# A change to a kernel

A Trainium2 kernel in Tile. Each change is traced through the code before it is run; then its result is given, and at the end why.

## The inputs

From the reference program:

~~~python
D_MODEL = 1024
BATCH = 1
SEQ = 256
DEPTH = 1
ATT_HEADS = 8
ATT_HEAD_DIM = 128
ATT_WIDTH = ATT_HEADS * ATT_HEAD_DIM
MOBA_BLOCK = 256
MOBA_TOPK = 3
Q_CHUNK = 128
ROPE_THETA = 500000.0
ROPE_DIM = ATT_HEAD_DIM // 4
GDN_HEADS = 8
GDN_KDIM = 128
GDN_VDIM = 128
GDN_KWIDTH = GDN_HEADS * GDN_KDIM
GDN_VWIDTH = GDN_HEADS * GDN_VDIM
CONV_WIDTH = 4
GDN_CHUNK = 64
EPS = 1e-6
NEG = -1e30
IN_SPLITS = [ATT_WIDTH, ATT_WIDTH, ATT_WIDTH, ATT_WIDTH,
             GDN_KWIDTH, GDN_KWIDTH, GDN_VWIDTH, GDN_VWIDTH,
             GDN_HEADS, GDN_HEADS,
             D_MODEL, D_MODEL]
IN_COLS = int(sum(IN_SPLITS))
IN_OFFSETS = [int(o) for o in np.cumsum(IN_SPLITS)[:-1]]
PLE_DIM = 256
MLA_HEADS = 8
MLA_NOPE_DIM = 64
MLA_ROPE_DIM = 32
MLA_V_DIM = 64
Q_LORA_RANK = 384
KV_LORA_RANK = 256
SB_HEADS = 8
SB_HEAD_DIM = 64
MLA_WIDTH = MLA_HEADS * MLA_V_DIM
SB_WIDTH = SB_HEADS * SB_HEAD_DIM
MIX_WIDTH = MLA_WIDTH + SB_WIDTH
ROPE_THETA_2 = 10000.0
Q_BLOCK = 128
def setup_inputs(seed=0):
    out = dict(first_inputs(seed))
    for name, value in second_inputs(seed + 1).items():
        if name != "x":
            out[name + "_2"] = value
    return out
def setup_inputs(seed=0):
    import zlib
    import numpy as np
    out = dict(_drawn_inputs(seed))
    spreads = {}
    factors = {'b_router_2': 2.797, 'b_gu_2': 8.0, 'b_dn_2': 8.0, 'g_ple_2': 22.497}
    for name, (base, spread) in spreads.items():
        noise = np.random.default_rng([zlib.crc32(name.encode()), seed]).standard_normal(out[name].shape)
        drawn = base * np.exp(spread * noise) if base else spread * noise
        out[name] = __import__('jax').numpy.asarray(drawn.astype(out[name].dtype))
    for name, factor in factors.items():
        out[name] = (out[name] * factor).astype(out[name].dtype)
    return out
~~~

## The kernel

This version passes the check below. Parts that the changes do not touch are left out, as marked.

~~~python
from contextlib import ExitStack
import concourse.bass as bass
import concourse.tile as tile
from concourse import mybir
from concourse._compat import with_exitstack
F32 = mybir.dt.float32
F32R = mybir.dt.float32r
I32 = mybir.dt.int32
U32 = mybir.dt.uint32
AF = mybir.ActivationFunctionType
ALU = mybir.AluOpType
AX = mybir.AxisListType
P = 128
S = 256
D = 1024
# ... lines 16 to 18 left out
def _consts():
# ... lines 20 to 31 left out
    for s in LEVELS:
        even = np.array([j for j in range(P) if (j // s) % 2 == 0])[None, :]
        lv.append((r // s == even // s + 1))
# ... lines 35 to 43 left out
    cols["iota"] = np.broadcast_to(c[:, :64], (P, 64))
    cols["fold"] = (r % 64) == np.arange(64)[None, :]
    cols["nhalf"] = np.full((P, 16), -0.5)
    off, at = {}, 0
# ... lines 48 to 54 left out
def tile_net(ctx: ExitStack, tc: tile.TileContext, a: dict, dbg=None):
    nc = tc.nc
    V, A, G, T, SY = nc.vector, nc.scalar, nc.gpsimd, nc.tensor, nc.sync
    dbg = dbg or {}
    cst = ctx.enter_context(tc.tile_pool(name="cst", bufs=1))
    st = ctx.enter_context(tc.tile_pool(name="st", bufs=1))
# ... lines 61 to 67 left out
    RAW, HL = 3, 2
    raws = [(st, RAW)]
    count = [0]
    def load(src, kc, n, pool=None):
        if pool is None:
            i = count[0] % sum(n_ for _, n_ in raws)
            count[0] += 1
            pool, nb = raws[0] if i < raws[0][1] else raws[1]
        else:
            pool, nb = pool
        raw = pool.tile([P, 2048], F32, name="raw", bufs=nb)
        SY.dma_start(raw[:, :kc * n].rearrange("p (k n) -> p k n", k=kc), src.rearrange("(k p) n -> p k n", p=P))
        return raw
    def piece(src, kc, n, raw=None):
        if raw is None:
            raw = load(src, kc, n)
        hi = st.tile([P, 2048], F32R, name="whi", bufs=HL)
        lo = st.tile([P, 2048], F32R, name="wlo", bufs=HL)
        m = kc * n
        split(hi[:, :m], lo[:, :m], raw[:, :m])
        v = lambda t: t[:, :m].rearrange("p (k n) -> p k n", k=kc)
        return v(hi), v(lo)
    def proj_rows(pp, w, W, xh, xl, evac):
        pcs = []
        for i in range(4):
            nh, k0 = i // 2, (i % 2) * 4
            src = W[k0 * P:(k0 + 4) * P, nh * 512:(nh + 1) * 512]
            if i < 2:
                hi, lo = piece(src, 4, 512)
                pcs.append([(hi[:, k], lo[:, k]) for k in range(4)])
            else:
                raw = load(src, 4, 512)
                pcs.append([])
                for q in range(2):
                    h_ = w.tile([P, 2, 512], F32R, name="w4")
                    l_ = w.tile([P, 2, 512], F32R, name="w4")
                    split(h_, l_, raw[:, q * 1024:(q + 1) * 1024].rearrange("p (k n) -> p k n", k=2))
                    pcs[-1] += [(h_[:, k], l_[:, k]) for k in range(2)]
        for t in range(2):
            ts = slice(t * P, (t + 1) * P)
            for nh in range(2):
                ps = pp.tile([P, 512], F32, name="pm")
                for k in range(8):
                    hi, lo = pcs[2 * nh + k // 4][k % 4]
                    T.matmul(ps, xh[:, k, ts], hi, start=k == 0, stop=False)
                    T.matmul(ps, xh[:, k, ts], lo, start=False, stop=False)
                    T.matmul(ps, xl[:, k, ts], hi, start=False, stop=k == 7)
                evac(t, nh, ps)
    def proj_tok_g(pp, w, xh, xl, nk, n, evac):
        ps = [pp.tile([P, 512], F32, name="pm") for _ in range(2)]
        step = min(nk, 2048 // n)
        for k0 in range(0, nk, step):
            kc = min(step, nk - k0)
            hi, lo = piece(w[k0 * P:(k0 + kc) * P], kc, n)
            for t in range(2):
                ts = slice(t * P, (t + 1) * P)
                for k in range(kc):
                    first, last = k0 + k == 0, k0 + k == nk - 1
                    T.matmul(ps[t][:, :n], xh[:, k0 + k, ts], hi[:, k], start=first, stop=False)
                    T.matmul(ps[t][:, :n], xh[:, k0 + k, ts], lo[:, k], start=False, stop=False)
                    T.matmul(ps[t][:, :n], xl[:, k0 + k, ts], hi[:, k], start=False, stop=last)
                    yield 3 * n / 2400.0
        for t in range(2):
            evac(t, ps[t][:, :n])
        yield 0.0
    def proj_T_g(pp, w, xh, xl, nk, evac):
        ps = [pp.tile([P, 512], F32, name="pm") for _ in range(2)]
        for k0 in range(0, nk, 4):
            hi, lo = piece(w[k0 * P:(k0 + 4) * P], 4, 512)
            for b in range(2):
                for j in range(2):
                    ns = slice((2 * b + j) * P, (2 * b + j + 1) * P)
                    o = ps[b][:, j * 256:(j + 1) * 256]
                    for k in range(4):
                        first = k0 + k == 0 and j == 0
                        last = k0 + k == nk - 1 and j == 1
                        T.matmul(o, hi[:, k, ns], xh[:, k0 + k], start=first, stop=False)
                        T.matmul(o, hi[:, k, ns], xl[:, k0 + k], start=False, stop=False)
                        T.matmul(o, lo[:, k, ns], xh[:, k0 + k], start=False, stop=last)
                    yield 1.3
        for b in range(2):
            evac(b, ps[b].rearrange("p (j t) -> p j t", j=2))
        yield 0.0
    def drain(g):
        for _ in g:
            pass
    def proj_tok(*x):
        drain(proj_tok_g(*x))
    def proj_T(*x):
        drain(proj_T_g(*x))
    def together(fill, gens, per=2.5):
        gens = list(gens)
        while True:
            alive = []
            for g in gens:
                for r in g:
                    alive.append(g)
                    break
            gens = alive
            t = 0.0
            while fill is not None and (t < per or not gens):
                r = next(fill, None)
                if r is None:
                    fill = None
                elif isinstance(r, float):
                    t += r
                else:
                    gens.append(r)
            if fill is None and not gens:
                return
    class Pool:
        def __init__(self, pool, **bufs):
            self.pool, self.bufs = pool, bufs
        def tile(self, shape, dt, name):
            return self.pool.tile(shape, dt, name=name, bufs=self.bufs[name])
    class Pair:
        def __init__(self, w):
            self.t = [w.tile([P, 4, S], F32R, name="w4") for _ in range(2)]
        def __getitem__(self, key):
            _, c, sl = key if len(key) == 3 else (*key, slice(None))
            return self.t[c // 4][:, c % 4, sl]
        def part(self, c0, n, sl=slice(None)):
            assert c0 // 4 == (c0 + n - 1) // 4
            return self.t[c0 // 4][:, c0 % 4:c0 % 4 + n, sl]
    class View:
        def __init__(self, pair, c0):
            self.p, self.c0 = pair, c0
        def __getitem__(self, key):
            return self.p[(key[0], key[1] + self.c0) + tuple(key[2:])]
    def rsqrt(ss, n, scale, eps, name):
        t = sm.tile([P, 16], F32, name="rs_t")
        r = sm.tile([P, 16], F32, name=name)
        V.tensor_scalar(t[:, :n], ss, scale, eps, ALU.mult, ALU.add)
        G.tensor_tensor(r[:, :n], t[:, :n], cc("nhalf")[:, :n], ALU.pow)
        return r
    def transpose(out, in_):
        k = in_.shape[0]
        T.transpose(out, in_, ident[:k, :k])
    def bc(ap, n):
        return ap[:, :, None].broadcast_to([ap.shape[0], ap.shape[1], n])
    def bm(ap, n):
        return ap[:, None, :].broadcast_to([ap.shape[0], n, ap.shape[1]])
    def split(hi, lo, src):
        A.copy(hi, src)
        V.tensor_sub(lo, src, hi.bitcast(F32))
    rows = [("pre_norm_w", 8), ("conv_w", 96), ("gdn_norm_w", 1), ("g_cq_2", 3), ("g_ckv_2", 2),
            ("g_out_mla_2", 4), ("g_out_sb_2", 4), ("g_attn_2", 8)]
    at, voff = 0, {}
    vr = cst.tile([P, P], F32, name="vrow0")
    for n, k in rows:
        voff[n] = at
        src = a[n]
        src = src.rearrange("o t (c p) -> (o t c) p", p=P) if n == "conv_w" else src.rearrange("o (c p) -> (o c) p", p=P)
        SY.dma_start(vr[at:at + k], src)
        at += k
    nrow = at
    vr2 = cst.tile([8, P], F32, name="vrow1")
    SY.dma_start(vr2, a["g_ple_2"].rearrange("o (c p) -> (o c) p", p=P))
    vT = cst.tile([P, 136], F32, name="vT")
    def vec(n, i=0):
        o = 128 if n == "g_ple_2" else voff[n]
        return vT[:, o + i:o + i + 1]
    def vecs(n, i, k):
        o = 128 if n == "g_ple_2" else voff[n]
        return vT[:, o + i:o + i + k]
    hres = cst.tile([P, 2, D], F32, name="hres")
    def norm_T(wk, pm, x, gname, xh, xl):
        for t in range(2):
            ss = sm.tile([P, 1], F32, name="n_ss")
            u = wk.tile([P, D], F32, name="w4")
            A.activation(u, x[:, t], AF.Square, accum_out=ss)
            r = rsqrt(ss, 1, 1.0 / D, EPS, "n_r")
            V.tensor_scalar(u, x[:, t], r[:, :1], None, ALU.mult)
            for b in range(2):
                ps = pm.tile([P, 4, P], F32, name="pm")
# ... lines 243 to 246 left out
                ts = slice(t * P, (t + 1) * P)
                split(xh.part(4 * b, 4, ts), xl.part(4 * b, 4, ts), uT)
    def softmax_T(wk, pm, heads, qT, kT, scale, normalise, res):
# ... lines 250 to 252 left out
        for t in range(2):
            pr = (p0, p1)[t]
            kn = (t + 1) * P
            per = 4 // (t + 1)
            ssum = sm.tile([P, 4], F32, name="sf_s")
            mx = sm.tile([P, 4], F32, name="sf_m")
            for b in range(t + 1):
                ps = pm.tile([P, per, kn], F32, name="pm")
                for j in range(per):
                    h = heads[b * per + j]
                    T.matmul(ps[:, j], qT(h)[:, t * P:(t + 1) * P], kT(h)[:, :kn], start=True, stop=True)
                V.tensor_tensor(pr[:, b * per:(b + 1) * per, :kn], ps, bm(cc("cneg")[:, 256 - kn:], per), ALU.add)
# ... lines 265 to 267 left out
            for j in range(4):
                A.activation(pr[:, j, :kn], pr[:, j, :kn], AF.Exp, bias=mx[:, j:j + 1], scale=scale,
# ... lines 270 to 274 left out
        PT = []
        dst = [wk.tile([P, 4, P], F32, name="w2") for _ in range(3)]
        for i, (pr, k0) in enumerate(((p0, 0), (p1, 0), (p1, P))):
            ps = pm.tile([P, 4, P], F32, name="pm")
            for j in range(4):
                transpose(ps[:, j], pr[:, j, k0:k0 + P])
            A.copy(dst[i], ps)
            PT.append(dst[i])
            yield 0.0
        res.append((PT, rsum))
    def rope(wk, dst, src, cos2, sin2, nh):
        t1 = sm.tile([P, 8, 32], F32, name="rp1", bufs=2)[:, :nh]
        t2 = sm.tile([P, 8, 32], F32, name="rp2", bufs=2)[:, :nh]
        V.tensor_tensor(t1, src, bm(cos2, nh), ALU.mult)
        V.tensor_tensor(t2[:, :, 0:16], src[:, :, 16:32], bm(sin2[:, 0:16], nh), ALU.mult)
        V.tensor_tensor(t2[:, :, 16:32], src[:, :, 0:16], bm(sin2[:, 16:32], nh), ALU.mult)
# ... lines 291 to 299 left out
    V.tensor_tensor(ang, bc(posf, 16), bm(cc("inv2"), 2), ALU.mult)
# ... lines 301 to 321 left out
    with ExitStack() as c1:
        wk = c1.enter_context(tc.tile_pool(name="wk", bufs=1))
        pp = c1.enter_context(tc.tile_pool(name="pp", bufs=4, space=bass.MemoryType.PSUM))
        pm = c1.enter_context(tc.tile_pool(name="ps", bufs=4, space=bass.MemoryType.PSUM))
# ... lines 326 to 330 left out
        ps = pm.tile([P, 256], F32, name="pm")
# ... lines 332 to 360 left out
        A.activation(sp, sp, AF.Exp, scale=-1.0)
        A.activation(sp, sp, AF.Ln, bias=1.0)
        V.scalar_tensor_tensor(gg, gg, 0.0, sp, ALU.max, ALU.add)
        V.scalar_tensor_tensor(gg, gg, -1.0, bm(ea, 2), ALU.mult, ALU.mult)
        ps = pm.tile([P, 4, 8], F32, name="pm")
# ... lines 366 to 374 left out
        def conv_half(hh, res):
            for i in range(3):
                cv = w.tile([P, 4, S], F32, name="w4")
                def ev(b, ps, i=i, cv=cv):
                    xpad = wk.tile([P, 2, 260], F32, name="xpad", bufs=2)
                    V.memset(xpad[:, :, 0:3], 0.0)
                    A.copy(xpad[:, :, 3:259], ps)
# ... lines 382 to 394 left out
                res.append(cv)
        oTb = [None, None]
        def four(f):
            ps = pm.tile([P, 4, P], F32, name="pm")
# ... lines 399 to 403 left out
        def gdn_half(hh, cq, ck, cv):
            hs = slice(hh * 4, hh * 4 + 4)
            KQ = [w.tile([P, 4, 2, P], F32, name="w4") for _ in range(2)]
# ... lines 407 to 410 left out
            for t in range(2):
                ts = slice(t * P, (t + 1) * P)
# ... lines 413 to 418 left out
                V.tensor_tensor(dm, dm, bm(uinc, 4), ALU.mult)
                yield 0.0
                tk = {}
                for nm, src, sc in (("q", cq, P ** -0.5), ("k", ck, None)):
                    dst = tk[nm] = w.tile([P, 4, P], F32, name="w2")
                    ps = four(lambda j, o: transpose(o, src[:, j, ts]))
# ... lines 425 to 434 left out
                V.tensor_tensor(kb, tk["k"], bc(bet[:, t, hs], P), ALU.mult)
                if t == 0:
                    V.tensor_tensor(kdec, tk["k"], bc(kdf[:, hs], P), ALU.mult)
                ps = four(lambda j, o: transpose(o, cv[:, j, ts]))
                V.tensor_tensor(vb[:, t], ps, bc(hbet[:, t, hs], P), ALU.mult)
                yield 0.0
                for src, dst in ((tk["k"], KT[:, :, ts]), (kb, KQ[t][:, :, 0]), (tk["q"], KQ[t][:, :, 1])):
                    ps = four(lambda j, o: transpose(o, src[:, j]))
                    A.copy(dst, ps)
# ... lines 444 to 446 left out
                    ps = pm.tile([P, 2, 2, P], F32, name="pm")
# ... lines 448 to 451 left out
                MT.append(mq[:, :, 0])
                QK.append(mq[:, :, 1])
                tt = w.tile([P, 4, P], F32, name="w2")
                V.tensor_tensor(tt, MT[t], bm(cc("nm1t"), 4), ALU.mult)
                V.tensor_tensor(tt, tt, bm(ident, 4), ALU.add)
# ... lines 457 to 459 left out
                A.copy(tn, ps)
                TT.append(tt)
                Ts.append(tn)
                yield 0.0
            for li, s in enumerate(LEVELS):
                ev = [Ts[t].rearrange("p h (b o s) -> p h b o s", o=2, s=s)[:, :, :, 0] for t in range(2)]
                ys, pss = [], []
                for t in range(2):
                    ps = pm.tile([P, 4, 64], F32, name="pm")
# ... lines 469 to 471 left out
                    V.tensor_tensor(y, ps, bm(cc("levels")[:, li * 64:(li + 1) * 64], 4), ALU.mult)
                    ys.append(y)
                yield 0.0
                for t in range(2):
                    ps = pm.tile([P, 4, 64], F32, name="pm")
                    for j in range(4):
                        T.matmul(ps[:, j], TT[t][:, j], ys[t][:, j], start=True, stop=True)
                    V.tensor_tensor(ev[t], ev[t], ps.rearrange("p h (b s) -> p h b s", s=s), ALU.subtract)
                yield 0.0
                for t in range(2):
                    ps = four(lambda j, o: transpose(o, Ts[t][:, j]))
                    tt = w.tile([P, 4, P], F32, name="w2")
                    A.copy(tt, ps)
                    TT[t] = tt
                yield 0.0
            vn = [w.tile([P, 4, P], F32, name="w2") for _ in range(2)]
            st_ = w.tile([P, 4, P], F32, name="w2")
            ps = heads4(lambda j: TT[0][:, j], lambda j: vb[:, 0, j])
            A.copy(vn[0], ps)
            yield 0.0
            ps = heads4(lambda j: kdec[:, j], lambda j: vn[0][:, j])
            A.copy(st_, ps)
# ... lines 494 to 496 left out
            A.copy(o[:, 0], ps)
# ... lines 498 to 504 left out
            A.copy(vn[1], ps)
            ps = heads4(lambda j: KQ[1][:, j, 1], lambda j: st_[:, j])
            V.tensor_tensor(o[:, 1], ps, bc(expG[:, 1, hs], P), ALU.mult)
# ... lines 508 to 525 left out
        def attn_proj(hh, tok):
            for i, nm in enumerate("qkv"):
                z = w.tile([P, 2, 4, P], F32, name="w4")
                def ev(t, ps, z=z, nm=nm):
                    p3 = ps.rearrange("p (h d) -> p h d", h=4)
                    A.copy(z[:, t], p3)
# ... lines 532 to 537 left out
        def attn_half(hh, tok):
            qk = {}
            for nm in "qk":
                d = w.tile([P, 4, S], F32, name="w4")
                for t in range(2):
                    ps = four(lambda j, o: transpose(o, tok[nm][:, t, j]))
                    A.copy(d[:, :, t * P:(t + 1) * P], ps)
                qk[nm] = d
                yield 0.0
            res = []
            yield from softmax_T(w, pm, range(4), lambda h: qk["q"][:, h], lambda h: qk["k"][:, h], P ** -0.5, True, res)
            PT, _ = res[0]
# ... lines 550 to 555 left out
            ps = pm.tile([P, 4, P], F32, name="pm")
# ... lines 557 to 561 left out
        def z_half(base, hh, res):
# ... lines 563 to 568 left out
            res.append(sz)
        def gate_half(br, hh, res):
# ... lines 571 to 575 left out
            res.append(gt)
        sza, szb, gates = [], [], []
        def fill():
# ... lines 579 to 595 left out
        together(fill(), [])
# ... lines 597 to 599 left out
        mg = [w.tile([P, 4, S], F32, name="w4") for _ in range(2)]
        for br, (sz, wn) in enumerate(((sza, "w_branch_a"), (szb, "w_branch_b"))):
# ... lines 602 to 621 left out
        pnw = w.tile([P, D], F32, name="w4")
        SY.dma_start(pnw, a["post_norm_w"].broadcast_to([P, D]))
        oo = [w.tile([P, D], F32, name="w4") for _ in range(2)]
        ssq = sm.tile([P, 2, 2], F32, name="po_ss")
        def ev(t, nh, ps):
            o = oo[t][:, nh * 512:nh * 512 + 512]
            A.copy(o, ps)
# ... lines 629 to 634 left out
            r = rsqrt(s1, 1, 1.0 / D, EPS, "n_r")
# ... lines 636 to 642 left out
    pv = keep.tile([P, 2, D], F32, name="pv")
    mh, ml = Pair(keep), Pair(keep)
    with ExitStack() as c2:
        wk = c2.enter_context(tc.tile_pool(name="wk2", bufs=1))
        pp = c2.enter_context(tc.tile_pool(name="pp2", bufs=4, space=bass.MemoryType.PSUM))
        pm = c2.enter_context(tc.tile_pool(name="ps2", bufs=4, space=bass.MemoryType.PSUM))
# ... lines 649 to 659 left out
        qtok = [w.tile([P, 8, 96], F32, name="w4") for _ in range(2)]
        ktok = [w.tile([P, 8, 96], F32, name="w4") for _ in range(2)]
# ... lines 662 to 664 left out
        def latent(src, n, c0_, gname):
            for t in range(2):
                ts = slice(t * P, (t + 1) * P)
# ... lines 668 to 672 left out
                A.activation(sq[:, :n], src[:, t, :n], AF.Square, accum_out=ss)
                r = rsqrt(ss, 1, 1.0 / n, EPS, "n_r")
                V.tensor_scalar(sq[:, :n], src[:, t, :n], r[:, :1], None, ALU.mult)
                yield 0.0
                m = n // P
                ps = pm.tile([P, 4, P], F32, name="pm")
# ... lines 679 to 684 left out
        def lora(g):
            def ev(t, ps):
                p3 = ps.rearrange("p (h d) -> p h d", h=4)
                q3 = qtok[t][:, 4 * g:4 * g + 4]
                A.copy(q3[:, :, 0:64], p3[:, :, 0:64])
                rope(w, q3[:, :, 64:96], p3[:, :, 64:96], c2f[:, t], s2f[:, t], 4)
            yield from proj_tok_g(pp, a["w_uq_2"][0][:, g * 384:(g + 1) * 384], lh, ll, 3, 384, ev)
            def ev2(t, ps):
                p3 = ps.rearrange("p (h d) -> p h d", h=4)
                A.copy(ktok[t][:, 4 * g:4 * g + 4, 0:64], p3[:, :, 0:64])
                A.copy(vm[:, t, 4 * g:4 * g + 4], p3[:, :, 64:128])
            yield from proj_tok_g(pp, a["w_ukv_2"][0][:, g * 512:(g + 1) * 512], View(lh, 4), View(ll, 4), 2, 512, ev2)
        def mla(g):
            qT = w.tile([P, 4, S], F32, name="w4")
            kT = w.tile([P, 4, S], F32, name="w4")
            for src, dst in ((qtok, qT), (ktok, kT)):
                for t in range(2):
                    ps = pm.tile([P, 4, P], F32, name="pm")
                    for j in range(4):
                        transpose(ps[:96, j], src[t][:, 4 * g + j])
                    A.copy(dst[:96, :, t * P:(t + 1) * P], ps[:96])
                yield 0.0
            res = []
            yield from softmax_T(w, pm, range(4), lambda h: qT[:96, h], lambda h: kT[:96, h], 96 ** -0.5, False, res)
            PT, rsum = res[0]
            for t in range(2):
                ps = pm.tile([P, 4, 64], F32, name="pm")
# ... lines 712 to 717 left out
        def stick(g, qsT, ksT, vs):
# ... lines 719 to 723 left out
            for par in range(2):
                rs = slice(64 * par, 64 * par + 64)
                z0 = pm.tile([P, 2, S], F32, name="pm")
                z1 = pm.tile([P, 2, P], F32, name="pm")
# ... lines 728 to 730 left out
                hs = slice(2 * par, 2 * par + 2)
                for z, sp, ls in ((z0, sp0[:, hs], ls0[:, hs]), (z1, sp1[:, hs], ls1[:, hs])):
# ... lines 733 to 737 left out
                    parts.append((sp, ls, zz))
                yield 0.0
            for ls in (ls0, ls1):
                A.activation(ls, ls, AF.Ln, bias=1.0)
# ... lines 742 to 744 left out
            V.tensor_tensor(sp0[:, :, 0:P], sp0[:, :, 0:P], bm(ustr, 4), ALU.mult)
            V.tensor_tensor(sp1, sp1, bm(ustr, 4), ALU.mult)
            yield 0.0
            for b in range(2):
                ps = pm.tile([P, 2, S], F32, name="pm")
# ... lines 750 to 754 left out
            ps = pm.tile([P, 4, P], F32, name="pm")
# ... lines 756 to 759 left out
            V.tensor_tensor(ls0[:, :, 0:P], ls0[:, :, 0:P], bm(ustr, 4), ALU.mult)
            V.tensor_tensor(ls1, ls1, bm(ustr, 4), ALU.mult)
            yield 0.0
            for t in range(2):
                ps = pm.tile([P, 4, 64], F32, name="pm")
                for j in range(4):
                    hs = slice((4 * g + j) * 64, (4 * g + j) * 64 + 64)
                    i = 2 * (j % 2) + j // 2
                    T.matmul(ps[:, j], ls0[:, i, t * P:(t + 1) * P], vs[:, 0, hs], start=True, stop=t == 0)
                    if t:
                        T.matmul(ps[:, j], ls1[:, i], vs[:, 1, hs], start=False, stop=True)
                A.copy(osb[:, t, 4 * g:4 * g + 4], ps)
                yield 0.0
        def fill2():
            yield from proj_tok_g(pp, w_in2[:, 0:384], xh, xl, 8, 384, lambda t, ps: A.copy(cq[:, t], ps))
            yield latent(cq, 384, 0, "g_cq_2")
            yield from proj_tok_g(pp, w_in2[:, 384:672], xh, xl, 8, 288, lambda t, ps: A.copy(ckv[:, t], ps))
# ... lines 777 to 780 left out
            yield from proj_T_g(pp, w_in2[:, 672:1184], xh, xl, 8, lambda b, ps: A.copy(qsT[:, 2 * b:2 * b + 2], ps))
            yield from lora(0)
            yield mla(0)
            yield from proj_T_g(pp, w_in2[:, 1184:1696], xh, xl, 8, lambda b, ps: A.copy(ksT[:, 2 * b:2 * b + 2], ps))
            yield from lora(1)
            yield mla(1)
            yield from proj_tok_g(pp, w_in2[:, 1696:2208], xh, xl, 8, 512, lambda t, ps: A.copy(vs[:, t], ps))
# ... lines 788 to 792 left out
            ps = pm.tile([P, 2, 2, P], F32, name="pm")
# ... lines 794 to 800 left out
            for nh in range(2):
                yield from proj_tok_g(pp, a["w_ple_proj_2"][0][:, nh * 512:nh * 512 + 512], qh, ql, 2, 512,
                                      lambda t, ps, nh=nh: A.copy(pv[:, t, nh * 512:nh * 512 + 512], ps))
        together(fill2(), [])
        for t in range(2):
            ts = slice(t * P, (t + 1) * P)
            for src, c0_, gname in ((om, 0, "g_out_mla_2"), (osb, 4, "g_out_sb_2")):
                sf = src[:, t].rearrange("p h d -> p (h d)")
# ... lines 809 to 813 left out
                ps = pm.tile([P, 4, P], F32, name="pm")
# ... lines 815 to 819 left out
    raw2 = ctx.enter_context(tc.tile_pool(name="raw2", bufs=1))
    raws.append((raw2, 5))
# ... lines 822 to 833 left out
    with ExitStack() as c3:
# ... lines 835 to 847 left out
        uh = [keep.tile([P, D], F32R, name="w4") for _ in range(2)]
        ul = [keep.tile([P, D], F32R, name="w4") for _ in range(2)]
        iota = cc("iota")
        iota32 = iota[:, 0:32]
        iota16 = iota[:, 0:16]
        with ExitStack() as c4:
            wk = c4.enter_context(tc.tile_pool(name="wk3", bufs=1))
# ... lines 855 to 859 left out
            gmo = wk.tile([P, D], F32, name="gmo")
            SY.dma_start(gmo, a["g_moe_2"].broadcast_to([P, D]))
            m8 = [wk.tile([P, 8], F32, name="m8", bufs=2) for _ in range(2)]
            lgs = []
            us = []
            for t in range(2):
                u = wk.tile([P, D], F32, name="u", bufs=2)
# ... lines 867 to 869 left out
                r = rsqrt(ss, 1, 1.0 / D, EPS, "n_r")
                for b in range(2):
                    hs = slice(b * 512, b * 512 + 512)
                    V.scalar_tensor_tensor(u[:, hs], hres[:, t, hs], r[:, :1], gmo[:, hs], ALU.mult, ALU.mult)
                    ps = pm.tile([P, 4, P], F32, name="pm")
                    for j in range(4):
                        transpose(ps[:, j], u[:, (4 * b + j) * P:(4 * b + j + 1) * P])
                    A.copy(uT[:, 4 * b:4 * b + 4], ps)
                lg = wk.tile([P, NE], F32, name="lg", bufs=2)
                ps = pm.tile([P, NE], F32, name="pm")
                for k in range(8):
                    T.matmul(ps, uT[:, k], wr[:, k], start=k == 0, stop=k == 7)
                V.tensor_tensor(lg, ps, brt, ALU.add)
                i8 = wk.tile([P, 8], U32, name="i8", bufs=2)
                f8 = wk.tile([P, 8], F32, name="f8", bufs=2)
                V.max(m8[t], lg)
                V.max_index(i8, m8[t], lg)
                V.tensor_copy(f8, i8)
                V.tensor_scalar(sel[:, t], iota32, f8[:, 0:1], None, ALU.is_equal)
                for k in range(1, 4):
                    V.scalar_tensor_tensor(sel[:, t], iota32, f8[:, k:k + 1], sel[:, t], ALU.is_equal, ALU.add)
                lgs.append(lg)
                us.append(u)
                split(uh[t], ul[t], u)
            ps = pm.tile([P, 3, NE], F32, name="pm")
            T.matmul(ps[:, 0], ustr, sel[:, 0], start=True, stop=True)
            T.matmul(ps[:, 1], ones, sel[:, 0], start=True, stop=False)
            T.matmul(ps[:, 1], ustr, sel[:, 1], start=False, stop=True)
            T.matmul(ps[:, 2], ones, sel[:, 0], start=True, stop=False)
            T.matmul(ps[:, 2], ones, sel[:, 1], start=False, stop=True)
            V.scalar_tensor_tensor(selp, ps[:, 0:2], 1.0, sel, ALU.add, ALU.mult)
            V.tensor_scalar(vm_, selp, -1.0, None, ALU.add)
            cnt = wk.tile([P, NE], F32, name="cnt")
            V.tensor_copy(cnt, ps[:, 2])
            for t in range(2):
                nm = wk.tile([P, 1], F32, name="nm", bufs=2)
                lg = lgs[t]
                V.tensor_scalar(nm, m8[t][:, 0:1], -1.0, None, ALU.mult)
                A.activation(lg, lg, AF.Exp, bias=nm)
                V.tensor_tensor(lg, lg, sel[:, t], ALU.mult)
                sg = wk.tile([P, 1], F32, name="sg", bufs=2)
                V.tensor_reduce(sg, lg, AX.X, ALU.add)
                V.reciprocal(sg, sg)
                V.tensor_scalar(gate[:, t], lg, sg, None, ALU.mult)
            for g in range(4):
                br = wk.tile([P, P], F32, name="br", bufs=2)
                SY.dma_start(br, a["b_gu_2"][0].rearrange("e (c p) -> (e c) p", p=P)[g * P:(g + 1) * P])
                ps = pm.tile([P, P], F32, name="pm")
                transpose(ps, br)
                A.copy(bguT[:, g * 8:(g + 1) * 8].rearrange("p e c -> p (e c)"), ps)
            V.tensor_scalar(ov, cnt, 64.0, None, ALU.is_gt)
            V.scalar_tensor_tensor(ov, cnt, 128.0, ov, ALU.is_gt, ALU.add)
            V.scalar_tensor_tensor(ov, cnt, 192.0, ov, ALU.is_gt, ALU.add)
            cs = [ce, wk.tile([P, NE], F32, name="cs")]
            V.tensor_copy(cs[1], ov)
            for i in range(5):
                s_, d_ = cs[(i + 1) % 2], cs[i % 2]
                n = 1 << i
                V.tensor_copy(d_[:, :n], s_[:, :n])
                V.tensor_tensor(d_[:, n:], s_[:, n:], s_[:, :NE - n], ALU.add)
            V.tensor_copy(novi, ce[:, NE - 1:NE])
            V.tensor_tensor(st0, ce, ov, ALU.subtract)
            o0 = wk.tile([P, NE], F32, name="o0")
            e0_ = wk.tile([P, 1], F32, name="e0_")
            x0 = wk.tile([P, NE], F32, name="x0", bufs=2)
            V.tensor_scalar(o0, st0, 0.0, None, ALU.is_equal)
            V.scalar_tensor_tensor(o0, ce, 0.0, o0, ALU.is_gt, ALU.mult)
            V.tensor_tensor(x0, o0, ov, ALU.mult)
            V.tensor_scalar(o0, x0, 0.0, None, ALU.is_gt)
            V.tensor_tensor(x0, o0, iota32, ALU.mult)
            V.tensor_reduce(e0_, x0, AX.X, ALU.add)
            V.tensor_copy(eidi, e0_)
            for t in range(2):
                x0 = wk.tile([P, NE], F32, name="x0", bufs=2)
                V.tensor_tensor(x0, o0, selp[:, t], ALU.mult)
                V.tensor_reduce(vo[:, t:t + 1], x0, AX.X, ALU.add)
                x0 = wk.tile([P, NE], F32, name="x0", bufs=2)
                V.tensor_tensor(x0, o0, gate[:, t], ALU.mult)
                V.tensor_reduce(go[:, t:t + 1], x0, AX.X, ALU.add)
            V.tensor_scalar(vo, vo, -65.0, None, ALU.add)
        wk = c3.enter_context(tc.tile_pool(name="wk4", bufs=1))
        ph = c3.enter_context(tc.tile_pool(name="ph", bufs=4, space=bass.MemoryType.PSUM))
# ... lines 952 to 963 stand in the diff
                for c_ in range(2):
                    ds_ = slice((2 * b + c_) * P, (2 * b + c_ + 1) * P)
                    for hl, uu in enumerate((uh, ul)):
                        for t in range(2):
# ... lines 968 to 1001 stand in the diff
                    T.matmul(ps[:, c_], hs[i][:, c_ * P:(c_ + 1) * P], cc("fold"), start=True, stop=True)
# ... lines 1003 to 1008 stand in the diff
            A.activation(sg, g, AF.Sigmoid, scale=1.702)
# ... lines 1010 to 1033 stand in the diff
                    ps = pm.tile([P, 512], F32, name="pm")
                    for i, (y, dg) in enumerate(zip(ys, dgs)):
# ... lines 1036 to 1041 stand in the diff
            ps = pm.tile([P, 16], F32, name="pm")
            transpose(ps, br)
            bi = wk.tile([P, 16], F32, name="bie")
            V.tensor_copy(bi, ps)
            return bi
        def blk(e):
            return dict(v=lambda t: vm_[:, t, e:e + 1], g=lambda t: gate[:, t, e:e + 1], bias=lambda: bguT[:, e],
                        up=lambda k: wgu[e * D + k * P:e * D + (k + 1) * P],
                        down=lambda q: wdn[e * D + 2 * q * P:e * D + (2 * q + 2) * P])
# ... lines 1051 to 1082 stand in the diff
            V.tensor_copy(gT[:NE], ps[:NE])
            for t in range(2):
                for nh in range(2):
                    ns = slice(nh * 512, nh * 512 + 512)
# ... lines 1087 to 1093 stand in the diff
                    ji = wk.tile([P, 2], I32, name="ji")
                    cur = wk.tile([P, 2, 2], F32, name="cur")
                    oh = wk.tile([P, NE], F32, name="oh")
                    x1 = wk.tile([P, NE], F32, name="x1")
                    bs = wk.tile([P, 2], F32, name="bs")
                    jf = wk.tile([P, 1], F32, name="jf")
                    V.tensor_copy(jf, iota16[:, bass.ds(jv, 1)])
                    V.tensor_scalar(x1, st0, jf, None, ALU.is_le)
                    V.scalar_tensor_tensor(oh, ce, jf, x1, ALU.is_gt, ALU.mult)
                    V.tensor_scalar(x1, st0, jf, -64.0, ALU.subtract, ALU.mult)
                    V.tensor_scalar(x1, x1, 65.0, None, ALU.add)
                    V.tensor_tensor(x1, x1, oh, ALU.mult)
                    V.tensor_reduce(bs[:, 0:1], x1, AX.X, ALU.add)
                    V.tensor_tensor(x1, oh, iota32, ALU.mult)
                    V.tensor_reduce(bs[:, 1:2], x1, AX.X, ALU.add)
                    V.tensor_copy(ji, bs)
                    for t in range(2):
                        V.tensor_tensor(x1, oh, selp[:, t], ALU.mult)
                        V.tensor_reduce(cur[:, 0, t:t + 1], x1, AX.X, ALU.add)
                        V.tensor_tensor(x1, oh, gate[:, t], ALU.mult)
# ... lines 1114 to 1123 stand in the diff
    with ExitStack() as c5:
        wk = c5.enter_context(tc.tile_pool(name="wk5", bufs=1))
        pm = pp = c5.enter_context(tc.tile_pool(name="ps5", bufs=8, space=bass.MemoryType.PSUM))
        w = Pool(wk, w4=13, w2=2)
        gf = wk.tile([P, D], F32, name="gf")
        SY.dma_start(gf, a["g_final_2"][None, :].broadcast_to([P, D]))
        xh = Pair(w)
        xl = Pair(w)
        norm_T(w, pm, hres, "g_ple_2", xh, xl)
        ssq = sm.tile([P, 2, 2], F32, name="po_ss")
        def ev(t, nh, ps):
            ns = slice(nh * 512, nh * 512 + 512)
            o = hres[:, t, ns]
            sg = wk.tile([P, 512], F32, name="sg", bufs=2)
            A.activation(sg, ps, AF.Sigmoid)
            V.tensor_tensor(sg, sg, pv[:, t, ns], ALU.mult)
            V.tensor_tensor(o, o, sg, ALU.add)
            A.activation(sg, o, AF.Square, accum_out=ssq[:, t, nh:nh + 1])
            if nh == 0:
                return
            s1 = sm.tile([P, 1], F32, name="po_s1")
            V.tensor_tensor(s1, ssq[:, t, 0:1], ssq[:, t, 1:2], ALU.add)
            r = rsqrt(s1, 1, 1.0 / D, EPS, "n_r")
            V.scalar_tensor_tensor(hres[:, t], hres[:, t], r[:, :1], gf, ALU.mult, ALU.mult)
            SY.dma_start(a["out"][0, t * P:(t + 1) * P], hres[:, t])
        proj_rows(pp, w, a["w_ple_gate_2"][0], xh, xl, ev)
_INS = ["x", "pre_norm_w", "w_in", "conv_w", "a_log", "dt_bias", "gdn_norm_w", "w_branch_a", "w_branch_b", "w_out",
        "post_norm_w", "p_2", "positions_2", "w_in_2", "g_attn_2", "g_cq_2", "w_uq_2", "g_ckv_2", "w_ukv_2",
        "g_out_mla_2", "g_out_sb_2", "w_o_2", "g_moe_2", "w_router_2", "b_router_2", "w_gu_2", "b_gu_2", "w_dn_2",
        "b_dn_2", "g_ple_2", "w_ple_gate_2", "w_ple_proj_2", "g_final_2"]
def kernel(**inputs):
    import numpy as np
    import concourse.bacc as bacc
    from concourse.bass_utils import run_bass_kernel_spmd
    nc = bacc.Bacc("TRN2", target_bir_lowering=False, num_devices=1)
    arrays, aps = {}, {}
    for name in _INS + ["const"]:
        v = np.ascontiguousarray(_CARR if name == "const" else inputs[name])
        arrays[f"in_{name}_dram"] = v
        aps[name] = nc.dram_tensor(f"in_{name}_dram", v.shape, mybir.dt.from_np(v.dtype), kind="ExternalInput").ap()
    aps["out"] = nc.dram_tensor("out_0_dram", (1, S, D), F32, kind="ExternalOutput").ap()
    with tile.TileContext(nc) as tc:
        tile_net(tc, aps)
    r = run_bass_kernel_spmd(nc, [arrays], core_ids=[0])
    return r.results[0]["out_0_dram"]
~~~

## The check

Each version is built for the chip and then run in the instruction-level simulator with its race detector on. The run must end, and the outputs must be finite and agree with the reference within bounds. A version can fail by a data race, a semaphore race, a deadlock, NaN or inf, wrong values, a read of memory that it has not written, or a refusal by the build. The simulator fills memory that was never written with NaN and refuses most reads of bytes that still belong to an earlier tile. Tile gives a tile its slot at its first write; tiles of one tag take their slots in the order in which the code first writes them, while other ready work may be reordered; a deadlock over slots is found when the kernel is built. The race detector takes semaphore waits and drains, with what follows from them, as order. Queue order serves between TensorE's matmuls and transposes, except in the row-tile case below; on another engine it does not order a compute instruction's write after an earlier compute instruction's read, whatever the distance. It also counts as data races, when nothing orders them, two engines on one PSUM bank and 32-partition quadrant, reads included; two matmuls from different row tiles of one tiling mode into one bank and quadrant; and two Pool instructions in which different Q7 cores both read or both write the same 16 partitions, the cores being counted from each operand's start partition. A wait on an engine's compute instruction covers its earlier compute instructions. Most reads of SBUF or PSUM bytes last written under another tensor's name are refused, padding included.

## Change 1, to the kernel above

~~~diff
--- before.py
+++ after.py
@@ -952,12 +952,12 @@
         pm = c3.enter_context(tc.tile_pool(name="pm4", bufs=4, space=bass.MemoryType.PSUM))
         wgu = a["w_gu_2"].rearrange("o e d f -> (o e d) f")
         wdn = a["w_dn_2"].rearrange("o e d f -> (o e d) f")
-        def gather(vcols):
-            nb = len(vcols)
+        def gather(bs):
+            nb = len(bs)
             dd = wk.tile([P, 2, 2, 64], F32R, name="dd", bufs=2)
             for t in range(2):
                 for i in range(nb):
-                    V.tensor_scalar(dd[:, t, i], iota, vcols[i](t), None, ALU.is_equal)
+                    V.tensor_scalar(dd[:, t, i], iota, bs[i]["v"](t), None, ALU.is_equal)
             xs = wk.tile([P, 8, 2, 2, 64], F32R, name="xs", bufs=2)
             for b in range(4):
                 ps = pm.tile([P, 2, 2, 2, 64], F32, name="pm")
@@ -968,34 +968,24 @@
                             T.matmul(ps[:, c_, hl, :nb], uu[t][:, ds_], dd[:, t, :nb], start=t == 0, stop=t == 1)
                 for i in range(nb):
                     A.copy(xs[:, 2 * b:2 * b + 2, i], ps[:, :, :, i])
-            return [xs[:, :, i].rearrange("p c l s -> p c (l s)") for i in range(nb)]
-        def scatter_rows(vcol, gcol):
+                yield
+            for i in range(nb):
+                bs[i]["xs"] = xs[:, :, i].rearrange("p c l s -> p c (l s)")
+        def scatter_rows(b):
             dg = wk.tile([P, 2, 2, 64], F32, name="dg", bufs=2)
             for t in range(2):
-                V.tensor_scalar(dg[:, t], bm(iota, 2), vcol(t), gcol(t), ALU.is_equal, ALU.mult)
+                V.tensor_scalar(dg[:, t], bm(iota, 2), b["v"](t), b["g"](t), ALU.is_equal, ALU.mult)
+            yield
             ps = pm.tile([P, 2, P], F32, name="pm")
             for t in range(2):
                 transpose(ps[:, t], dg[:, t].rearrange("p a s -> p (a s)"))
-            dgT = wk.tile([P, 2, P], F32, name="dgT", bufs=3)
+            dgT = wk.tile([P, 2, P], F32, name="dgT", bufs=5)
             A.copy(dgT, ps)
-            return dgT
-        def up(rgu, xs):
-            hp = [ph.tile([P, 512], F32, name="ph") for _ in range(4)]
-            for k in range(8):
-                hi, lo = piece(rgu(k), 1, 2048)
-                for n in range(4):
-                    ns = slice(n * 512, n * 512 + 512)
-                    T.matmul(hp[n], xs[:, k], hi[:, 0, ns], start=k == 0, stop=False)
-                    T.matmul(hp[n], xs[:, k], lo[:, 0, ns], start=False, stop=k == 7)
-            res = []
-            for i in range(2):
-                hs = wk.tile([P, D], F32, name="hs", bufs=2)
-                for n in range(2):
-                    A.copy(hs[:, n * 512:n * 512 + 512], hp[2 * i + n])
-                res.append(hs)
-            return res
-        def swiglu(hs, bias):
+            b["dg"] = dgT
+            yield
+        def swiglu(hs, bias, b):
             gl = []
+            bias = bias()
             for i in range(2):
                 ps = pm.tile([P, 8, 64], F32, name="pm")
                 for c_ in range(8):
@@ -1003,6 +993,7 @@
                 g = wk.tile([P, 8, 64], F32, name="sw", bufs=4)
                 V.tensor_tensor(g, ps, bc(bias[:, i * 8:i * 8 + 8], 64), ALU.add)
                 gl.append(g)
+                yield
             g, l = gl
             sg = wk.tile([P, 8, 64], F32, name="sw", bufs=4)
             V.tensor_scalar(g, g, 7.0, None, ALU.min)
@@ -1010,24 +1001,12 @@
             V.tensor_scalar(l, l, 7.0, -7.0, ALU.min, ALU.max)
             V.tensor_tensor(g, g, sg, ALU.mult)
             V.scalar_tensor_tensor(g, l, 1.0, g, ALU.add, ALU.mult)
+            yield
             act = wk.tile([P, 8, 2, 64], F32R, name="act", bufs=2)
             split(act[:, :, 0], act[:, :, 1], g)
-            return act
-        def down(rdn, act):
-            yp = [pm.tile([P, 512], F32, name="pm") for _ in range(2)]
-            for q in range(4):
-                hi, lo = piece(rdn(q), 2, 1024)
-                for k in range(2):
-                    aw = act[:, 2 * q + k].rearrange("p l s -> p (l s)")
-                    for n in range(2):
-                        ns = slice(n * 512, n * 512 + 512)
-                        T.matmul(yp[n], aw, hi[:, k, ns], start=q + k == 0, stop=False)
-                        T.matmul(yp[n], aw, lo[:, k, ns], start=False, stop=q == 3 and k == 1)
-            y = wk.tile([P, D], F32, name="y", bufs=2)
-            for n in range(2):
-                A.copy(y[:, n * 512:n * 512 + 512], yp[n])
-            return y
-        def combine(ys, dgs):
+            b["act"] = act
+        def combine(bs):
+            ys, dgs = [b["y"] for b in bs], [b["dg"] for b in bs]
             for t in range(2):
                 for nh in range(2):
                     ns = slice(nh * 512, nh * 512 + 512)
@@ -1036,6 +1015,7 @@
                         T.matmul(ps, dg[:, t], y[:, ns], start=i == 0, stop=i == len(ys) - 1)
                     o = hres[:, t, ns]
                     V.tensor_tensor(o, o, ps, ALU.add)
+                    yield
         def bias_of(ev):
             br = wk.tile([16, P], F32, name="bre")
             SY.dma_start(br, a["b_gu_2"][0].rearrange("e (c p) -> e c p", p=P)[bass.ds(ev, 1)].rearrange("o c p -> (o c) p"))
@@ -1051,32 +1031,95 @@
         def dyn(v, g, ev):
             return dict(v=v, g=g, bias=lambda: bias_of(ev), up=lambda k: wgu[bass.ds(ev * D + k * P, P)],
                         down=lambda q: wdn[bass.ds(ev * D + q * 2 * P, 2 * P)])
-        def run(blocks, hooks):
-            todo = None
+        def run(blocks, more=None, hook=None):
+            nb = len(blocks)
+            order = []
+            for i in range(nb + 1):
+                if i < nb:
+                    order += [(blocks[i]["up"](k), 1, 2048) for k in range(8)]
+                if i:
+                    order += [(blocks[i - 1]["down"](q), 2, 1024) for q in range(4)]
+            order = iter(order)
+            ready = []
+            def nxt():
+                if ready:
+                    raw, kc, n = ready.pop(0)
+                else:
+                    src, kc, n = next(order)
+                    raw = load(src, kc, n)
+                return piece(None, kc, n, raw)
+            chores = []
+            def chore():
+                while chores:
+                    try:
+                        next(chores[0])
+                        return
+                    except StopIteration:
+                        chores.pop(0)
+            def flush():
+                while chores:
+                    chore()
+            chores += [gather(blocks[0:2]), scatter_rows(blocks[0])]
+            flush()
             done = []
-            for i, b in enumerate(blocks):
-                if i == 0:
-                    nxt = gather([q["v"] for q in blocks[0:2]])
-                if i % 2 == 0:
-                    xs = nxt
-                b["dg"] = scatter_rows(b["v"], b["g"])
-                hs = up(b["up"], xs[i % 2])
-                if i % 2 and i + 1 < len(blocks):
-                    nxt = gather([q["v"] for q in blocks[i + 1:i + 3]])
-                if todo:
-                    done.append((down(todo[1]["down"], todo[0]), todo[1]["dg"]))
-                if len(done) == 2:
-                    combine(*zip(*done))
-                    done.clear()
-                todo = (swiglu(hs, b["bias"]()), b)
-                if i in hooks:
-                    hooks[i]()
-            done.append((down(todo[1]["down"], todo[0]), todo[1]["dg"]))
-            combine(*zip(*done))
+            for i in range(nb + 1):
+                if i < nb:
+                    b = blocks[i]
+                    hp = [ph.tile([P, 512], F32, name="ph") for _ in range(4)]
+                    for k in range(8):
+                        hi, lo = nxt()
+                        for n in range(4):
+                            ns = slice(n * 512, n * 512 + 512)
+                            T.matmul(hp[n], b["xs"][:, k], hi[:, 0, ns], start=k == 0, stop=False)
+                            T.matmul(hp[n], b["xs"][:, k], lo[:, 0, ns], start=False, stop=k == 7)
+                        chore()
+                    flush()
+                    hs = []
+                    for g in range(2):
+                        hs.append(wk.tile([P, D], F32, name="hs", bufs=2))
+                        for n in range(2):
+                            A.copy(hs[g][:, n * 512:n * 512 + 512], hp[2 * g + n])
+                    chores.append(swiglu(hs, b["bias"], b))
+                if i:
+                    b = blocks[i - 1]
+                    flush_ = i == nb
+                    if flush_:
+                        flush()
+                    yp = [pm.tile([P, 512], F32, name="pm") for _ in range(2)]
+                    for q in range(4):
+                        hi, lo = nxt()
+                        for k in range(2):
+                            aw = b["act"][:, 2 * q + k].rearrange("p l s -> p (l s)")
+                            for n in range(2):
+                                ns = slice(n * 512, n * 512 + 512)
+                                T.matmul(yp[n], aw, hi[:, k, ns], start=q + k == 0, stop=False)
+                                T.matmul(yp[n], aw, lo[:, k, ns], start=False, stop=q == 3 and k == 1)
+                        chore()
+                    b["y"] = wk.tile([P, D], F32, name="y", bufs=2)
+                    for n in range(2):
+                        A.copy(b["y"][:, n * 512:n * 512 + 512], yp[n])
+                    done.append(b)
+                if len(done) == 2 or i == nb:
+                    chores.append(combine(done))
+                    done = []
+                if i + 1 < nb:
+                    chores.append(scatter_rows(blocks[i + 1]))
+                if i % 2 == 0 and i + 2 < nb:
+                    chores.append(gather(blocks[i + 2:i + 4]))
+                if more and i in more:
+                    chores.append(more[i]())
+                if hook and i == hook[0]:
+                    flush()
+                    for _ in range(HOLD):
+                        src, kc, n = next(order)
+                        ready.append((load(src, kc, n, (raw2, 5)), kc, n))
+                    hook[1]()
+                    count[0] = 0
+            flush()
         def biases():
             bdn = wk.tile([P, D], F32, name="y", bufs=2)
             SY.dma_start(bdn[:NE], a["b_dn_2"][0])
-            gT = wk.tile([P, 2, P], F32, name="dgT", bufs=3)
+            gT = wk.tile([P, 2, P], F32, name="dgT", bufs=5)
             ps = pm.tile([P, 2, P], F32, name="pm")
             for t in range(2):
                 transpose(ps[:NE, t], gate[:, t])
@@ -1087,7 +1130,11 @@
                     ps = pm.tile([P, 512], F32, name="pm")
                     T.matmul(ps, gT[:NE, t], bdn[:NE, ns], start=True, stop=True)
                     V.tensor_tensor(hres[:, t, ns], hres[:, t, ns], ps, ALU.add)
+                    yield
+        HOLD = 5
         def further():
+            both = raws[:]
+            raws[:] = both[:1]
             nov = nc.values_load(novi[0:1, 0:1], min_val=0, max_val=NJ)
             with tc.If(nov > 1):
                 with tc.For_i(1, nov) as jv:
@@ -1114,10 +1161,11 @@
                         V.tensor_reduce(cur[:, 1, t:t + 1], x1, AX.X, ALU.add)
                     V.tensor_scalar(cur[:, 0], cur[:, 0], bs[:, 0:1], None, ALU.subtract)
                     ej = nc.values_load(ji[0:1, 1:2], engines=[mybir.EngineType.SP], min_val=0, max_val=NE - 1)
-                    run([dyn(lambda t: cur[:, 0, t:t + 1], lambda t: cur[:, 1, t:t + 1], ej)], {})
+                    run([dyn(lambda t: cur[:, 0, t:t + 1], lambda t: cur[:, 1, t:t + 1], ej)])
+            raws[:] = both
         ev = nc.values_load(eidi[0:1, 0:1], engines=[mybir.EngineType.SP], min_val=0, max_val=NE - 1)
         blocks = [blk(e) for e in range(NE)] + [dyn(lambda t: vo[:, t:t + 1], lambda t: go[:, t:t + 1], ev)]
-        run(blocks, {2: biases, 4: further})
+        run(blocks, {2: biases}, (6, further))
     if "h3" in dbg:
         SY.dma_start(dbg["h3"].rearrange("(t p) d -> p t d", p=P), hres)
         return
~~~

### Trace

1. Hunks in order.
   - `gather(bs)` becomes a generator. It uses tags `dd` (2 slots), `xs` (2 slots) and `pm`, yields after each `b`, and stores `bs[i]["xs"]` at its end.
   - `scatter_rows(b)` becomes a generator. `dgT` goes from 3 to 5 slots, 1 KiB per partition each.
   - `up` and `down` move inline into `run`. `swiglu` becomes a generator that sets `b["act"]` (`act`, 2 slots).
   - `combine` and `biases` yield.
   - `run` gets an `order` of weight loads, a `ready` list, a `chores` queue and a hook.
   - `further` narrows `raws` to the `st` pool. The hook moves from block 4 to block 6, after `HOLD = 5` loads into `raw2`.

2. First trips of `run`. `blocks` has 32 + 1 entries, so nb = 33. Before the loop, `gather(blocks[0:2])` and `scatter_rows(blocks[0])` are flushed, which sets `xs` for 0 and 1 and `dg` 0.
   - Trip i = 0: eight up pieces, `chore()` finds nothing, `hs` is copied. `swiglu(0)`, `scatter_rows(1)` and `gather(2:4)` are queued.
   - Trip i = 1: calls 1 to 3 take `swiglu` to its third yield. Call 4 ends it, sets `act`, and starts `scatter_rows`. Call 6 starts `gather`, and `flush()` finishes it.
   - Is `b["act"]` present before the down of block 0? Yes, that flush precedes it.

3. Are later `act` values in time? From i = 1, `swiglu(i)` is queued onto an empty list and gets four `chore()` calls in the down loop: first half, second half, the yield before `act`, then the end. So `act(i)` is written at q = 3, behind the last matmuls that read `act(i-1)`. That is at most two live tiles in two slots. The last one, `swiglu(32)`, ends in the down of block 31, before trip 33 reads it.

4. PSUM in the down loop. `yp` holds two `pm` slots from q = 0 until its copies. `swiglu` writes one `pm` tile at q = 0 and one at q = 1, which makes four in four slots. Each `swiglu` tile is released by `V.tensor_tensor(g, ps, ...)`. With `ph` at four banks, the total is eight. Two live tiles never share a bank, so matmuls and evacuations of different tiles do not collide.

5. Load order against consumption. `order` is up(0), then up(i) followed by down(i-1), and finally down(32). The loop calls `nxt()` 8 times when i < nb and 4 times when i > 0, in that sequence. Shapes (1, 2048) and (2, 1024) match the indexing of `hi`. Nothing is off by one.

6. `y`, `dg` and `biases`. `combine([0, 1])` is queued at i = 2 and runs in trip 3 before `biases`, which was queued behind it. So `bdn` takes a `y` slot after a `combine` that frees both. The flush in trip 3 precedes `b["y"]` of block 2. For `dgT` at that point, 2, 3 and `gT` are live, within 5. The space growth is 2 KiB and the total cannot be formed from the printed lines.

7. The hook at i = 6, raw slots. `flush()` empties the queue, then five `load(src, kc, n, (raw2, 5))` take up(7) pieces k = 0..4, filling all five `raw2` slots. Their readers come after the hook. Can the body still load? `raws[:] = both[:1]` leaves `sum` = 3, so every load inside the loop goes to `st`. After it, `count[0] = 0`, and the next fresh load (k = 5) lands in `st`. By count 3, when `raw2` is named again, the held pieces have been popped. The raw slots hold up.

8. The same hook, other tags held across it. The body calls `run([dyn(...)])`, which allocates from the same `wk4` pool.
   - `hs`: `swiglu(6)` has finished, so both slots are free.
   - `act`: `act(6)` is kept for the down in trip 7. The body needs one, total two.
   - `y`: `combine([4, 5])` was flushed, so both are free. The body needs one.
   - `dgT`: 6 and 7 are kept, plus one in the body, within 5.
   - `ph`: trip 6's banks were evacuated into `hs`.

9. `xs` at the hook. Which `xs` tiles still have readers ahead?
   - `gather(blocks[6:8])` was queued at i = 4 and run in trip 5. Its tile X67 serves block 6 in trip 6 and block 7 in trip 7, through `T.matmul(hp[n], b["xs"][:, k], ...)`. Trip 7 comes after the hook.
   - At i = 6, `if i % 2 == 0 and i + 2 < nb` holds (8 < 33), so `gather(blocks[8:10])` is queued. That line stands before the hook test, and the hook's first act is `flush()`, so the gather runs to its end. Its tile X89 is written and read only in trips 8 and 9.

   Both slots of `xs = wk.tile([P, 8, 2, 2, 64], F32R, name="xs", bufs=2)` are therefore held when `hook[1]()` starts. The body's `run` opens with `chores += [gather(blocks[0:2]), ...]; flush()`, which writes a third `xs` tile inside `tc.For_i`.

10. Can X67 be released earlier by reordering? Its release depends on all its accessors, including block 7's up matmuls. Those write `hp` tiles of tag `ph`, and the body's own `hp` tiles of that tag are written earlier in code order. First writes within a tag keep that order, so block 7's matmuls cannot precede the body's up. The body's up reads the body's `xs`, which waits for X67's slot. The cycle is body `xs` → release of X67 → block 7 `hp` → body `hp` → body `xs`. Everything under `tc.If(nov > 1)` is also scheduled as one unit, so later matmuls cannot enter it.

11. Did the earlier placement have this? The old hook ran after block 4, and its `gather` ran only on odd i, so only the tile for 4 and 5 was live and the body had the second slot. In the new code an even hook index together with the flush fills both. `further` is built whatever `nov` is at run time, so input values do not matter.

12. Remaining places. `dd` is consumed inside `gather`, so its slots are free. The last gather has nb = 1 and writes and reads only `[:nb]`. `bias()` is evaluated at the first `next`, and `ev` exists by then. `gT` and `bdn` are written on the `:NE` rows that are read. None of these fails.

13. Weighing. The chores' ordering, the PSUM count and the held raw loads are consistent. The `xs` tag needs three live tiles in two slots at the hook, on every schedule, and it is met while slots are assigned during the build. The forecast is a slot deadlock found at build time, ahead of any numerical result.

Verdict before the run: it deadlocks (chance of passing: 4 in 100).

### Result

The version deadlocked.

~~~text
DeadlockException: Deadlock detected!
Tile raw_8182 (needed by I-8183, InstDMACopy from kernel.py::79) is waiting for a slot of tag 'raw' (without tag= or offset=, a tile's tag is its name) of pool 'raw2' (bufs=5); all of that tag's slots are held by raw_7712, raw_7714, raw_7716, raw_7718, raw_7720.
Tile xs_7787 (needed by I-7736, BassTileConditionalBlock from kernel.py::1139) is waiting for a slot of tag 'xs' (without tag= or offset=, a tile's tag is its name) of pool 'wk4' (bufs=2); all of that tag's slots are held by xs_7259, xs_7667.
If the tiles on a line above must be live at the same time, raise bufs= for their tag or give some of them another tag.
  line 1213, in kernel: with tile.TileContext(nc) as tc:
~~~

## Trying a fix

Step 9 found this: `xs_7787` is the loop body's tile, and the slots held by `xs_7259` and `xs_7667` belong to blocks 6, 7 and 8, 9. `raw_8182` merely waits behind the block, for the five held pieces. Queueing the gather after the hook frees one slot.

~~~diff
--- before.py
+++ after.py
@@ -1105,6 +1105,4 @@
                 if i + 1 < nb:
                     chores.append(scatter_rows(blocks[i + 1]))
-                if i % 2 == 0 and i + 2 < nb:
-                    chores.append(gather(blocks[i + 2:i + 4]))
                 if more and i in more:
                     chores.append(more[i]())
@@ -1116,4 +1114,6 @@
                     hook[1]()
                     count[0] = 0
+                if i % 2 == 0 and i + 2 < nb:
+                    chores.append(gather(blocks[i + 2:i + 4]))
             flush()
         def biases():
~~~

At the hook only the tile for blocks 6 and 7 stays live, so the body takes the second `xs` slot, and `gather(blocks[8:10])` takes it afterwards in trip 7, whose flush still precedes trip 8. In trip 3 `biases` now precedes `gather(blocks[4:6])`, which shares only `pm` with it. No space is added. The remaining risk is a fault behind the deadlock, such as the unprinted space total or the bounds; a pass is likely. Chance of passing: 86 in 100.

The patched version passed the check.

The run confirms that holding back one gather ends the deadlock, and that no further fault of the kinds checked hid behind it; the patched version was not run on a chip. This cures the fault for the check: at the hook two `xs` tiles are wanted in place of three. It gives up only the gathering of blocks 8 and 9 before the loop; `HOLD`, the hook index and the chores stay.

## Why change 1 failed

The deciding rule is that a slot returns only after its tile's last reader, and a conditional scheduled as one unit cannot let a later reader in between. It follows from the way Tile releases and assigns slots. Before the change, the order of events protected `gather` and its two slots, not the slot count itself: no next pair had been gathered when the conditional was built.

On a chip. The build stops while the instructions are being ordered, so no program exists and nothing reaches a chip.

The trace in hindsight. Steps 9 and 10 decided it, and they hold. Step 4 leaves out one `pm` tile: at block 32 `bias()` is `bias_of(ev)`, which writes another at q = 0 and releases it by `V.tensor_copy(bi, ps)`, so the slots still suffice.

Step 7 stands although the message also lists `raw2`. The fresh loads after `count[0] = 0` go three times to `st` and next to `raw2`, so the `raw2` line fits the fourth and is only a consequence; the pass with `HOLD` kept at 5 agrees.

Step 8's counts still apply, since the patched version keeps the hook at index 6. Step 11 says that the old `gather` ran only on odd i; it also ran at `i == 0`, for blocks 0 and 1, whose tile has no reader left by block 4, so its conclusion is unchanged. Step 6 left the space total open; the patched version, with the same tiles, was built.

To carry over. When a change moves a conditional body that allocates from shared tags, or moves other work across one, count for each tag the tiles already written that have a reader which comes after the body and cannot be scheduled before it, including prefetches flushed just before it. Add at least the body's own tiles that must be live at once, and compare the sum with the tag's slots; a larger sum deadlocks the build.
